# A change to a kernel

A Trainium2 kernel in Tile. Each change is traced through the code before it is run; then its result is given, and at the end why.

## The inputs

From the reference program:

~~~python
D_MODEL = 1024
BATCH = 1
SEQ = 256
DEPTH = 2
CTX_LEN = 256
GRID_W = 64
D_FF = 2816
N_MOD = 9
ROPE_BASE = 10000.0
Q_BLOCK = 128
NEG_INF = -1e30
EPS = 1e-6
SUBLN_EPS = 1e-5
MLA_HEADS = 4
MLA_Q_RANK = 256
MLA_KV_RANK = 128
MLA_NOPE = 64
MLA_ROPE = 32
MLA_V = 64
MLA_SCALE = (MLA_NOPE + MLA_ROPE) ** -0.5
DIFF_HEADS = 4
DIFF_HEAD = 32
DIFF_V = 2 * DIFF_HEAD
DIFF_SCALE = DIFF_HEAD ** -0.5
NA_HEADS = 4
NA_HEAD = 64
NA_ROWS = 8
NA_COLS = 16
NA_SCALE = NA_HEAD ** -0.5
GQA_HEADS = 4
GQA_KV_HEADS = 2
GQA_HEAD = 64
WINDOW = 128
GQA_SCALE = GQA_HEAD ** -0.5
N_BRANCH = 4
BRANCH_W = 256
DIFF_QK_W = DIFF_HEADS * 2 * DIFF_HEAD
DIFF_V_W = DIFF_HEADS * DIFF_V
NA_W = NA_HEADS * NA_HEAD
GQA_Q_W = GQA_HEADS * GQA_HEAD
GQA_KV_W = GQA_KV_HEADS * GQA_HEAD
IN_SIZES = (MLA_Q_RANK, MLA_KV_RANK, MLA_ROPE,
            DIFF_QK_W, DIFF_QK_W, DIFF_V_W,
            NA_W, NA_W, NA_W,
            GQA_Q_W, GQA_KV_W, GQA_KV_W)
IN_COLS = 2464
~~~

The reference program's inputs, by name, type and shape:

~~~text
x: float32 [1, 256, 1024]
c: float32 [1, 1024]
ctx: float32 [1, 256, 1024]
c_ctx: float32 [1024]
w_ada: float32 [2, 1024, 9216]
b_ada: float32 [2, 9216]
norm_ffn1: float32 [2, 1024]
ffn1_w_gu: float32 [2, 1024, 5632]
ffn1_w_down: float32 [2, 2816, 1024]
norm_mix: float32 [2, 1024]
w_in: float32 [2, 1024, 2464]
mla_q_norm: float32 [2, 256]
mla_w_uq: float32 [2, 256, 384]
mla_kv_norm: float32 [2, 128]
mla_w_ukv: float32 [2, 128, 512]
diff_lam: float32 [2, 4, 32]
diff_subln: float32 [2, 64]
na_rpb: float32 [2, 4, 15, 31]
gqa_sink: float32 [2, 4]
w_branch: float32 [2, 4, 256, 1024]
w_gate: float32 [2, 4, 1024, 1024]
b_gate: float32 [2, 4, 1024]
w_out: float32 [2, 1024, 1024]
norm_ffn2: float32 [2, 1024]
ffn2_w_gu: float32 [2, 1024, 5632]
ffn2_w_down: float32 [2, 2816, 1024]
final_norm: float32 [1024]
~~~

## The kernel

This version passes the check below. Parts that the changes do not touch are left out, as marked.

~~~python
import math
from contextlib import ExitStack
import numpy as np
import concourse.bass as bass
import concourse.tile as tile
import concourse.bacc as bacc
from concourse import mybir
from concourse.masks import make_identity
F32 = mybir.dt.float32
F32R = mybir.dt.float32r
I32 = mybir.dt.int32
AF = mybir.ActivationFunctionType
ALU = mybir.AluOpType
AX = mybir.AxisListType
PSUM = bass.MemoryType.PSUM
P = 128
D = 1024
KD = D // P
S = 256
T = 512
FF = 2816
KF = FF // P
DEPTH = 2
NMOD = 9
EPS = 1e-6
SUB_EPS = 1e-5
NEG = -1e30
GRID_W = 64
# ... lines 29 to 40 stand in the diff
def body(nc, tc, es, a):
    pers = es.enter_context(tc.tile_pool(name="pers", bufs=1))
    wp = es.enter_context(tc.tile_pool(name="wp", bufs=5))
    up = es.enter_context(tc.tile_pool(name="up", bufs=8))
    tp = es.enter_context(tc.tile_pool(name="tp", bufs=2))
    psmm = es.enter_context(tc.tile_pool(name="psmm", bufs=4, space=PSUM))
    pss = es.enter_context(tc.tile_pool(name="pss", bufs=2, space=PSUM))
    pst = es.enter_context(tc.tile_pool(name="pst", bufs=1, space=PSUM))
    psa = es.enter_context(tc.tile_pool(name="psa", bufs=1, space=PSUM))
    ident = pers.tile([P, P], F32, name="ident")
    make_identity(nc, ident)
    ones = pers.tile([P, 1], F32, name="ones")
    nc.vector.memset(ones, 1.0)
    blk = pers.tile([P, 2], F32, name="blk")
    nc.vector.memset(blk, 0.0)
    nc.vector.memset(blk[0:64, 0:1], 1.0)
    nc.vector.memset(blk[64:128, 1:2], 1.0)
    par = pers.tile([P, PAR_N], F32, name="par")
    nc.sync.dma_start(par, a["par"])
    def part(name):
        o, shape = PAR[name]
        n = int(np.prod(shape))
        v = par[:, o:o + n]
        if len(shape) == 1:
            return v
        names = "abcd"[:len(shape)]
        return v.rearrange(f"p ({' '.join(names)}) -> p {' '.join(names)}", **{c: d for c, d in zip(names, shape)})
    cpart, gains, gfin, bada, bgate, qng, kvg, subg, sink = [part(n) for n in PAR]
    h = []
    for k in range(KD):
        t = pers.tile([P, T], F32, name=f"h{k}")
# ... lines 72 to 78 stand in the diff
    rev = con[:, 6 * S:6 * S + P]
    sel = con[:, 6 * S + P:6 * S + P + 2]
    nsink = pers.tile([P, DEPTH, 4], F32, name="nsink")
    nc.vector.tensor_scalar(nsink, sink, -1.0, None, op0=ALU.mult)
    dlam = tp.tile([P, DEPTH, 4, 32], F32, name="dlam", tag="nt", bufs=3)
    nc.scalar.dma_start(dlam, a["dlam"])
    nlam = pers.tile([P, DEPTH], F32, name="nlam")
    for l in range(DEPTH):
        lam_init = 0.8 - 0.6 * math.exp(-0.3 * l)
        pr = tp.tile([P, 2, 32], F32, name="pr", tag="small64")
        d2 = dlam[:, l].rearrange("p (a b) d -> p a b d", b=2)
        nc.vector.tensor_mul(pr, d2[:, :, 0, :], d2[:, :, 1, :])
        sm = tp.tile([P, 2], F32, name="sm", tag="sm2")
        nc.vector.tensor_reduce(sm, pr, axis=AX.X, op=ALU.add)
# ... lines 93 to 96 left out
        nc.vector.tensor_scalar(nlam[:, l:l + 1], dd, -lam_init, None, op0=ALU.add)
    subl = pers.tile([P, DEPTH], F32, name="subl")
    for l in range(DEPTH):
        nc.vector.tensor_scalar(subl[:, l:l + 1], subg[:, l:l + 1], 1.0 - (0.8 - 0.6 * math.exp(-0.3 * l)), None, op0=ALU.mult)
    def weights(src, shape):
        n = shape[1] * shape[2]
        raw = wp.tile([P, 1024], F32, name="wraw", tag="wraw", bufs=3)
        rv = raw[:, :n].rearrange("p (k c) -> p k c", k=shape[1])
        nc.sync.dma_start(rv, src)
        hi = wp.tile([P, 1024], F32R, name="whi", tag="whi")
        lo = wp.tile([P, 1024], F32R, name="wlo", tag="wlo")
        nc.scalar.copy(hi[:, :n], raw[:, :n])
        nc.vector.tensor_sub(lo[:, :n], raw[:, :n], hi[:, :n])
        return (hi[:, :n].rearrange("p (k c) -> p k c", k=shape[1]),
                lo[:, :n].rearrange("p (k c) -> p k c", k=shape[1]))
    def mm3(ps, lw, rw, start, stop):
        (lh, ll), (rh, rl) = lw, rw
        nc.tensor.matmul(ps, lh, rh, start=start, stop=False)
        nc.tensor.matmul(ps, lh, rl, start=False, stop=False)
        nc.tensor.matmul(ps, ll, rh, start=False, stop=stop)
    def rsqrt_cols(ps, n, inv, eps):
        v = tp.tile([P, 8], F32, name="rv", tag="rv")
        nc.vector.tensor_scalar(v[:, :n], ps, inv, eps, op0=ALU.mult, op1=ALU.add)
        y = tp.tile([P, 8], F32, name="ry", tag="ry")
        q = tp.tile([P, 8], F32, name="rq", tag="rq")
        nc.vector.tensor_scalar(y[:, :n].bitcast(I32), v[:, :n].bitcast(I32), -0.5, 1597463007.0, op0=ALU.mult, op1=ALU.add)
        for _ in range(3):
            nc.vector.tensor_mul(q[:, :n], y[:, :n], y[:, :n])
# ... lines 125 to 143 stand in the diff
            self.n = {hv: 0 for hv in halves}
        def add(self, k, hv):
            if hv not in self.acc:
                return
            acc = self.acc[hv]
            src = h[k][:, hv[0]:hv[1]]
            if self.n[hv] == 0:
                nc.scalar.activation(acc, src, AF.Square)
            else:
                sq = tp.tile([P, S], F32, name="sq", tag="nt", bufs=3)
                nc.scalar.activation(sq, src, AF.Square)
                nc.vector.tensor_add(acc, acc, sq)
            self.n[hv] += 1
    def new_u():
# ... lines 158 to 206 stand in the diff
        m = mods[(l, i)]
        w = pool.tile([P, D], F32, name="wa", tag="wa", bufs=2)
        nc.sync.dma_start(w, a["wada"][(l * NMOD + i - 2) * KD + t])
        for v in range(2):
            junk = pool.tile([P, D], F32, name="junk", tag="junk", bufs=1)
            nc.vector.scalar_tensor_tensor(junk, w, 1.0, sbc[:, v], op0=ALU.mult, op1=ALU.mult, accum_out=m[:, t, v:v + 1])
    def ada_end(l, i):
        m = mods[(l, i)]
        nc.vector.tensor_add(m, m, bada[:, l, i].unsqueeze(2).to_broadcast([P, KD, 2]))
        if i in (1, 4, 7):
            g = gains[:, {1: 0, 4: 2, 7: 4}[i] + l].unsqueeze(2).to_broadcast([P, KD, 2])
            nc.vector.scalar_tensor_tensor(m, m, 1.0, g, op0=ALU.add, op1=ALU.mult)
        if i in (2, 8):
            nc.vector.tensor_scalar(m, m, 0.5, None, op0=ALU.mult)
    def ada_jobs(l, ids):
        return [(l, i, t) for i in ids for t in range(KD)]
# ... lines 223 to 233 stand in the diff
                    ada_end(l, i)
    def residual(k, ps, hv, off, gate):
        v = 0 if hv == LAT else 1
# ... lines 237 to 243 stand in the diff
            nc.scalar.activation(sg[:, :ntok], pg[:, :ntok], AF.Silu)
            af = fp.tile([P, T], F32, name="af", tag="af", bufs=3)
            nc.vector.tensor_mul(af[:, :ntok], sg[:, :ntok], pu[:, :ntok])
            ah = fp.tile([P, T], F32R, name="ah", tag="ah", bufs=10)
            al = fp.tile([P, T], F32R, name="al", tag="al", bufs=10)
            nc.scalar.copy(ah[:, :ntok], af[:, :ntok])
            nc.vector.tensor_sub(al[:, :ntok], af[:, :ntok], ah[:, :ntok])
# ... lines 251 to 256 stand in the diff
            j = j0
# ... lines 258 to 264 stand in the diff
                    act.append(activate(group[2 * e][1], group[2 * e + 1][1]))
                    jobs.run(2)
                j = 2
            for j in range(j, j1):
                g = pair(j)
                for w_, p_ in g:
                    for k in range(KD):
                        mm3(p_[:, :ntok], wk(w_, k), uk(u, k, 0, ntok), k == 0, k == KD - 1)
                act.append(activate(g[0][1], g[1][1]))
                jobs.run(2)
            nk = j1 - j0
            last = c == len(FF_CHUNKS) - 1
            skew = SKEW if last and len(halves) > 1 else 0
            def down(m, w_, lo, hi):
                ps = psmm.tile([P, 512], F32, name="pd", tag="mm")
                for k in range(nk):
                    mm3(ps[:, :hi - lo], wk(w_, k), (act[k][0][:, lo:hi], act[k][1][:, lo:hi]), k == 0, k == nk - 1)
                return ps
            for m in range(KD - skew):
                ps = down(m, weights(a[wd][l, m, :, j0:j1, :], [P, nk, P]), 0, ntok)
                for hv in halves:
                    residual(m, ps, hv, hv[0], gate)
                    if last:
                        nstats.add(m, hv)
                jobs.run(1)
            if last:
                tail = []
                for m in range(KD - skew, KD):
                    def f(hv, m=m, w_=weights(a[wd][l, m, :, j0:j1, :], [P, nk, P])):
                        residual(m, down(m, w_, *hv), hv, 0, gate)
                        nstats.add(m, hv)
                    tail.append(f)
                finish_phase(tail, nstats, halves, nxt)
# ... lines 298 to 304 stand in the diff
        def tile_(name, tag, bufs, dt=F32):
            return mp.tile([P, T], dt, name=name, tag=tag, bufs=bufs)
        def xt(name="x"):
            return tile_(name, "x", NX)
        def qk(name, dt=F32R):
            return tile_(name, "qk", NQK, dt)
        def mm_psum(name):
            return psmm.tile([P, 512], F32, name=name, tag="mm")
        def proj(tile_id, ntok):
            w_ = weights(a["win"][l, tile_id], [P, KD, P])
            ps = mm_psum("pj")
            for k in range(KD):
                mm3(ps[:, :ntok], wk(w_, k), uk(u, k, 0, ntok), k == 0, k == KD - 1)
            return ps
        def rotate(dst, src, which, rows=(0, P)):
            r0, r1 = rows
            tab = 0 if which == 32 else 2
            sh = tp.tile([P, S], F32, name="sh", tag="nt", bufs=3)
            nc.vector.stream_shuffle(sh[r0:r1], src[r0:r1, :S], SH32 if which == 32 else SH64)
            nc.vector.tensor_mul(sh[r0:r1], sh[r0:r1], rope[r0:r1, tab + 1])
            nc.vector.tensor_mul(dst[r0:r1, :S], src[r0:r1, :S], rope[r0:r1, tab])
            nc.vector.tensor_add(dst[r0:r1, :S], dst[r0:r1, :S], sh[r0:r1])
        def evac(ps, ntok, scale=None, which=0):
# ... lines 328 to 335 left out
        def vtok(src_list, width):
            pv = [mm_psum("pv") for _ in range(4)]
            k0 = 0
            for src, nk in src_list:
                w_ = weights(src, [P, nk, width])
                for kk in range(nk):
                    k = k0 + kk
                    for t in range(4):
                        mm3(pv[t][:, :width], uk(u, k, t * P, (t + 1) * P), wk(w_, kk), k == 0, k == KD - 1)
                k0 += nk
            return pv
# ... lines 347 to 350 left out
        def gate_part(i, part):
            sg = mp.tile([P, 2, T], F32, name="sig", tag="sig", bufs=2)
            for e in range(2):
                m = part * 2 + e
                w_ = weights(a["wgate"][l, i, m], [P, KD, P])
                ps = mm_psum("pgt")
                for k in range(KD):
                    mm3(ps[:, :nq], wk(w_, k), uk(u, k, 0, nq), k == 0, k == KD - 1)
                nc.vector.tensor_scalar(sg[:, e, :nq], ps[:, :nq], bgate[:, l, i, m:m + 1], None, op0=ALU.add)
            nc.scalar.activation(sg[:, :, :nq], sg[:, :, :nq], AF.Sigmoid)
            sigs[(i, part)] = sg
        def merge_part(i, part):
            y, sg = ys[i], sigs.pop((i, part))
            if part % 2 == 0:
                wbs[i] = weights(a["wbr"][l, i, part // 2], [P, 2, 512])
            wb = wbs[i]
            for e in range(2):
                m = part * 2 + e
                ps = mm_psum("pbr")
                c0 = (m % 4) * P
                for k in range(2):
                    mm3(ps[:, :nq], (wb[0][:, k, c0:c0 + P], wb[1][:, k, c0:c0 + P]), (y[k][0][:, :nq], y[k][1][:, :nq]), k == 0, k == 1)
                if i == 0:
                    nc.vector.tensor_mul(merged[:, m, :nq], ps[:, :nq], sg[:, e, :nq])
                else:
                    nc.vector.tensor_mul(sg[:, e, :nq], ps[:, :nq], sg[:, e, :nq])
# ... lines 377 to 404 stand in the diff
            wq = weights(a["wuq"][l], [P, 2, 384])
            for hd in range(4):
                if hd % 2 == 0:
                    pk = mm_psum("pk")
                    mm3(pk, (wkv[0][:, 0, hd * 64:hd * 64 + P], wkv[1][:, 0, hd * 64:hd * 64 + P]), ckn, True, True)
                kt_ = qk("mk", F32)
                r0 = (hd % 2) * 64
                nc.vector.tensor_copy(kt_[0:64], pk[r0:r0 + 64])
                nc.scalar.copy(kt_[64:96], kr[64:96])
                pq = mm_psum("pq")
                for k in range(2):
                    mm3(pq[:96, :nq], (wq[0][:, k, hd * 96:(hd + 1) * 96], wq[1][:, k, hd * 96:(hd + 1) * 96]), (cqn[k][0][:, :nq], cqn[k][1][:, :nq]), k == 0, k == 1)
                qt_ = qk("mq", F32)
                nc.scalar.activation(qt_[:96, :nq], pq[:96, :nq], AF.Copy, scale=MLA_SCALE)
                rotate(qt_, qt_, 32, (64, 96))
                Q["A", hd], K["A", hd] = [qt_[:96]], [kt_[:96]]
# ... lines 421 to 427 left out
        def diff_proj(p, is_q):
            ntok = nq if is_q else T
            x = evac(proj((DQ if is_q else DK) + p, ntok), ntok, DIFF_SCALE if is_q else None, 32)
            xh, xl = tile_("xh", "xs", 4, F32R), tile_("xl", "xs", 4, F32R)
            nc.scalar.copy(xh[:, :ntok], x[:, :ntok])
            nc.vector.tensor_sub(xl[:, :ntok], x[:, :ntok], xh[:, :ntok])
            DX[p, is_q] = (xh, xl)
        def diff_stack(hd):
            for n in range(2):
                r = (hd % 2) * 64 + n * 32
                for is_q, which in ((False, (0, 1, 0)), (True, (0, 0, 1))):
                    ntok = nq if is_q else T
                    t_ = qk("ds")
                    for b, w_ in enumerate(which):
                        nc.gpsimd.dma_start(t_[b * 32:(b + 1) * 32, :ntok], DX[hd // 2, is_q][w_][r:r + 32, :ntok])
# ... lines 443 to 451 stand in the diff
            if scale is not None:
                nc.scalar.activation(t_[r0:r0 + 64, :nq], src[r0:r0 + 64, :nq], AF.Copy, scale=scale)
                nc.vector.scalar_tensor_tensor(t_[r1:r1 + 64, :nq], src[r0:r0 + 64, :nq], scale, t_[r0:r0 + 64, :nq], op0=ALU.mult, op1=ALU.subtract)
            else:
                nc.scalar.copy(t_[r0:r0 + 64, :nq], src[r0:r0 + 64, :nq])
                nc.vector.tensor_sub(t_[r1:r1 + 64, :nq], src[r0:r0 + 64, :nq], t_[r0:r0 + 64, :nq])
            return [t_, t_]
        def stack_k(src, r0):
            kh, kl = qk("kh"), qk("kl")
            r1 = 64 - r0
            nc.scalar.copy(kh[r0:r0 + 64], src[r0:r0 + 64])
            nc.vector.tensor_sub(kl[r0:r0 + 64], src[r0:r0 + 64], kh[r0:r0 + 64])
            for t_ in (kh, kl):
                nc.gpsimd.dma_start(t_[r1:r1 + 64], t_[r0:r0 + 64])
# ... lines 466 to 490 left out
        bias = {}
        def na_bias(hd):
            b_ = mp.tile([P, 2, S], F32, name="nab", tag="nab", bufs=1)
# ... lines 494 to 502 left out
        class Unit:
            def __init__(self, br, hd, hv, qt):
                self.br, self.hd, self.hv, self.qt = br, hd, hv, qt
                self.k0 = 0 if hv == LAT else S
                self.nkey = T - self.k0
            def score(self):
# ... lines 509 to 511 left out
                for n in range(2 if br == "B" else 1):
# ... lines 513 to 515 left out
                    qs, ks = Q[key], K[key]
# ... lines 517 to 550 left out
            def turn(self):
                kt = self.nkey // P
                tps = pst.tile([P, 4, P], F32, name="tps", tag="t")
# ... lines 554 to 558 left out
        def values(units):
# ... lines 560 to 563 left out
            for b in range(kt):
                for un in units:
                    nc.tensor.matmul(av[un.qt * 64:(un.qt + 1) * 64], V[br](u0.k0 // P + b, hd), un.pT[:, b], start=b == 0, stop=b == kt - 1)
            if hd % 2 == 0 and hv == LAT:
                yf[br] = xt("yf")
            r0 = (hd % 2) * 64
            for un in units:
                nc.vector.tensor_copy(yf[br][r0:r0 + 64, hv[0] + un.qt * P:hv[0] + (un.qt + 1) * P], av[un.qt * 64:(un.qt + 1) * 64])
        def finish_pair(br, p):
            y = yf.pop(br)
# ... lines 574 to 595 stand in the diff
        def M(i, p):
# ... lines 597 to 605 stand in the diff
            "B3": [lambda: na_proj(0), G(1, 0)],
            "C0": [M(1, 0), lambda: na_proj(1), lambda: na_bias(1)],
            "C1": [G(1, 1), M(1, 1), lambda: na_bias(2)],
            "C2": [G(1, 2), M(1, 2), lambda: na_bias(3)],
            "C3": [G(1, 3), M(1, 3), g_k, lambda: g_q(0)],
            "D0": [G(2, 0), M(2, 0), lambda: g_q(1)],
            "D1": [G(2, 1), M(2, 1)],
            "D2": [G(2, 2), M(2, 2)],
            "D3": [G(2, 3), M(2, 3), G(3, 0)],
        }
        units = [Unit(br, hd, hv, qt) for br in "ABCD" for hd in range(4) for hv in qh for qt in range(2)]
        per = 2 * len(qh)
        units[0].score()
        for n, un in enumerate(units):
# ... lines 620 to 664 left out
        tail = []
        for m in range(KD - skew, KD):
            def f(hv, m=m, w_=weights(a["wout"][l, m], [P, KD, P])):
                residual(m, out_mm(w_, *hv), hv, 0, gate)
                nstats.add(m, hv)
            tail.append(f)
        finish_phase(tail, nstats, qh, nxt)
        return nstats
    both = (LAT, CTX)
    stats = Stats(both)
    for k in range(KD):
        for hv in both:
            stats.add(k, hv)
    def first_opening(stats, nrm, pair, fp):
        st = fp.tile([P, KD, 32], F32, name="st", tag="st", bufs=1)
        nc.vector.memset(st, 0.0)
        nc.scalar.activation(st[:, :, 0:2], cpart, AF.Silu)
        A, B = nrm.A, nrm.B
        group = []
# ... lines 684 to 690 stand in the diff
                nc.sync.dma_start(w, a["wada0"][f, :, 2 * n:2 * n + 2])
                for z in range(2):
# ... lines 693 to 701 stand in the diff
            for i in range(2):
                nc.tensor.matmul(pb[:, 2 * i:2 * i + 2], ev[:, i * P:(i + 1) * P], sel, start=True, stop=True)
# ... lines 704 to 718 stand in the diff
    nrm = norm(0, 1)
# ... lines 720 to 726 stand in the diff
                    return [(weights(a["wgu1"][0, j, e], [P, KD, P]), psmm.tile([P, 512], F32, name="pgu", tag="mm")) for e in range(2)]
                def opening(stats=stats, nrm=nrm, fp=fp):
# ... lines 729 to 750 stand in the diff
        nc.sync.dma_start(a["out_0_dram"][k], t)
PAR_SHAPES = [("cpart", (KD, 2)), ("gains", (6, KD)), ("gfin", (KD,)), ("bada", (DEPTH, NMOD, KD)), ("bgate", (DEPTH, 4, KD)), ("qng", (DEPTH, 2)),
              ("kvg", (DEPTH, 1)), ("subg", (DEPTH,)), ("sink", (DEPTH, 4))]
PAR, PAR_N = {}, 0
for _n, _s in PAR_SHAPES:
    PAR[_n] = (PAR_N, _s)
    PAR_N += int(np.prod(_s))
CON_N = 6 * S + P + 2
NX, NQK, NY, NP, NPT = 4, 9, 3, 2, 3
NBW = 127
def layout(i):
    f = {k: np.asarray(v) for k, v in i.items()}
    o = {}
    z = np.zeros
    def kmaj(w, ncol):
        *lead, K, C = w.shape
        n = len(lead)
        w = w.reshape(*lead, K // P, P, C // ncol, ncol)
        return w.transpose(*range(n), n + 2, n + 1, n, n + 3)
    o["hT"] = np.concatenate([f["x"][0], f["ctx"][0]], 0).T.reshape(KD, P, T)
    o["cc"] = np.broadcast_to(np.stack([f["c"][0], f["c_ctx"]])[None], (P, 2, D))
    o["wada"] = f["w_ada"].transpose(0, 2, 1).reshape(DEPTH * NMOD * KD, P, D)[2 * KD:]
    o["wada0"] = f["w_ada"][0, :, :2 * D].reshape(KD, P, 2, KD, P).transpose(3, 1, 0, 2, 4).reshape(KD, P, KD, 2 * P)
    o["bada"] = f["b_ada"].reshape(DEPTH, NMOD, KD, P).transpose(3, 0, 1, 2)
    o["gains"] = np.concatenate([f["norm_ffn1"], f["norm_mix"], f["norm_ffn2"]], 0).reshape(6, KD, P).transpose(2, 0, 1)
    o["gfin"] = f["final_norm"].reshape(KD, P).T
    for n in "12":
        w = f[f"ffn{n}_w_gu"].reshape(DEPTH, D, 2, FF).transpose(0, 2, 1, 3)
        o["wgu" + n] = kmaj(w, P).transpose(0, 2, 1, 3, 4, 5)
# ... lines 780 to 786 stand in the diff
    o["wukv"] = kv.transpose(0, 1, 3, 2, 4).reshape(DEPTH, P, 1, 512)
    o["qng"] = f["mla_q_norm"].reshape(DEPTH, 2, P).transpose(2, 0, 1)
    o["kvg"] = f["mla_kv_norm"].reshape(DEPTH, 1, P).transpose(2, 0, 1)
    o["subg"] = np.concatenate([f["diff_subln"]] * 2, 1).T
    o["dlam"] = np.broadcast_to(f["diff_lam"][None], (P, DEPTH, 4, 32))
    o["sink"] = np.broadcast_to(f["gqa_sink"][None], (P, DEPTH, 4))
    o["rpb"] = np.pad(f["na_rpb"], ((0, 0), (0, 0), (0, 0), (48, 48)))
    wb = f["w_branch"].reshape(DEPTH, 4, 4, 64, D)
    wb = np.concatenate([wb[:, :3], wb[:, 3:][:, :, [0, 2, 1, 3]]], 1).reshape(DEPTH, 4, 256, D)
    o["wbr"] = kmaj(wb, 512)
    o["wgate"] = kmaj(f["w_gate"], P)
    o["bgate"] = f["b_gate"].reshape(DEPTH, 4, KD, P).transpose(3, 0, 1, 2)
    o["wout"] = kmaj(f["w_out"], P)
    t = np.arange(S)
    pos = np.stack([t // GRID_W, t % GRID_W]).astype(np.float32)
    def tables(dim):
        half = dim // 2
        fr = np.power(np.float32(10000.0), -np.arange(0, half, 2, dtype=np.float32) / np.float32(half)).astype(np.float32)
        c, s = z((P, S), np.float32), z((P, S), np.float32)
        for p in range(P):
            r = p % dim
            ax, w = r // half, r % half
            ang = pos[ax] * fr[w % (half // 2)]
            c[p] = np.cos(ang)
            s[p] = np.sin(ang) if w >= half // 2 else -np.sin(ang)
        return c, s
    o["rope"] = np.stack([*tables(32), *tables(64)], 1)
    q, k = np.arange(P)[:, None], np.arange(P)[None, :]
    o["gmask"] = np.stack([np.where(k <= q, 0.0, NEG), np.where(k >= q, 0.0, NEG)], 1).astype(np.float32)
    qc, kc = (np.arange(P) % GRID_W)[:, None], (np.arange(S) % GRID_W)[None, :]
    cs = np.clip(qc - 8, 0, GRID_W - 16)
    o["nmask"] = np.where((kc >= cs) & (kc < cs + 16), 0.0, NEG).astype(np.float32)[(P - 1 - np.arange(P)) ^ 64]
    o["rev"] = np.eye(P, dtype=np.float32)[(P - 1 - np.arange(P)) ^ 64]
    o["cpart"] = np.stack([f["c"][0], f["c_ctx"]]).reshape(2, KD, P).transpose(2, 1, 0)
    o["par"] = np.concatenate([o.pop(n).reshape(P, -1) for n in PAR], 1)
    sel = (np.arange(P)[:, None] % 32 == np.arange(2)[None]).astype(np.float32)
    o["con"] = np.concatenate([o.pop(n).reshape(P, -1) for n in ("rope", "gmask", "nmask", "rev")] + [sel], 1)
    return {k_: np.ascontiguousarray(v) for k_, v in o.items()}
def build(arrays):
    nc = bacc.Bacc("TRN2", target_bir_lowering=False, num_devices=1)
    aps = {}
    for n, v in arrays.items():
        aps[n] = nc.dram_tensor(n, v.shape, mybir.dt.from_np(v.dtype), kind="ExternalInput").ap()
    aps["out_0_dram"] = nc.dram_tensor("out_0_dram", (KD, P, S), F32, kind="ExternalOutput").ap()
    with tile.TileContext(nc) as tc, ExitStack() as es:
        body(nc, tc, es, aps)
    return nc
def kernel(**inputs):
# ... lines 835 to 838 left out
    o = np.asarray(r.results[0]["out_0_dram"])
    return np.ascontiguousarray(o.reshape(D, S).T).reshape(1, S, D)
~~~

## The check

Each version is built for the chip and then run in the instruction-level simulator with its race detector on. The run must end, and the outputs must be finite and agree with the reference within bounds. A version can fail by a data race, a semaphore race, a deadlock, NaN or inf, wrong values, a read of memory that it has not written, or a refusal by the build. The simulator fills memory that was never written with NaN and refuses most reads of bytes that still belong to an earlier tile. Tile gives a tile its slot at its first write; tiles of one tag take their slots in the order in which the code first writes them, while other ready work may be reordered; a deadlock over slots is found when the kernel is built.

## Change 1, to the kernel above

~~~diff
--- before.py
+++ after.py
@@ -29,12 +29,12 @@
 MLA_SCALE = (64 + 32) ** -0.5
 DIFF_SCALE = 32 ** -0.5
 Q8 = 64 ** -0.5
-WIN_TILES = [list(range(0, 128)), list(range(128, 256)), list(range(256, 384)), list(range(384, 416)) * 4,
+WIN_TILES = [list(range(0, 128)), list(range(128, 256)), list(range(256, 384)),
              list(range(416, 544)), list(range(544, 672)), list(range(672, 800)), list(range(800, 928)),
              list(range(1184, 1312)), list(range(1312, 1440)), list(range(1440, 1568)), list(range(1568, 1696)),
              list(range(1952, 2016)) + list(range(2080, 2144)), list(range(2016, 2080)) + list(range(2144, 2208)),
              list(range(2208, 2336))]
-CQ, CKV, KR, DQ, DK, NQ, NK, GQ, GK = 0, 2, 3, 4, 6, 8, 10, 12, 14
+CQ, CKV, DQ, DK, NQ, NK, GQ, GK = 0, 2, 3, 5, 7, 9, 11, 13
 FF_CHUNKS = [(0, 8), (8, 16), (16, 22)]
 LAT = (0, S)
 CTX = (S, T)
@@ -72,7 +72,6 @@
         nc.scalar.dma_start(t, a["hT"][k])
         h.append(t)
     con = pers.tile([P, CON_N], F32, name="con")
-    nc.scalar.dma_start(con, a["con"])
     rope = con[:, 0:4 * S].rearrange("p (a b) -> p a b", a=4)
     gmask = con[:, 4 * S:5 * S].rearrange("p (a b) -> p a b", a=2)
     nmask = con[:, 5 * S:6 * S]
@@ -125,19 +124,20 @@
             nc.vector.scalar_tensor_tensor(q[:, :n], q[:, :n], -0.5, v[:, :n], op0=ALU.mult, op1=ALU.mult)
             nc.vector.scalar_tensor_tensor(y[:, :n], q[:, :n], 1.5, y[:, :n], op0=ALU.add, op1=ALU.mult)
         return y
-    def rms(acc, ntok, dim, eps, heads=1):
-        nt = ntok // P
-        ps1 = pss.tile([P, 512], F32, name="ps1", tag="s")
-        for t in range(nt):
-            nc.tensor.matmul(ps1[:, t * heads:(t + 1) * heads], acc[:, t * P:(t + 1) * P], ones if heads == 1 else blk, start=True, stop=True)
-        y = rsqrt_cols(ps1[:, :nt * heads], nt * heads, 1.0 / dim, eps)
-        ps2 = pss.tile([P, 512], F32, name="ps2", tag="s")
-        for t in range(nt):
-            w = P // heads
+    def rms_cols(acc, ntok, dim, eps, heads=1):
+        n = ntok // P * heads
+        ps = pss.tile([P, 512], F32, name="ps1", tag="s")
+        for t in range(ntok // P):
+            nc.tensor.matmul(ps[:, t * heads:(t + 1) * heads], acc[:, t * P:(t + 1) * P], ones if heads == 1 else blk, start=True, stop=True)
+        return rsqrt_cols(ps[:, :n], n, 1.0 / dim, eps)
+    def rms_rows(y, ntok, heads=1):
+        ps = pss.tile([P, 512], F32, name="ps2", tag="s")
+        w = P // heads
+        for t in range(ntok // P):
             for e in range(heads):
                 c = t * heads + e
-                nc.tensor.matmul(ps2[e * w:(e + 1) * w, t * P:(t + 1) * P], y[:, c:c + 1].to_broadcast([P, w]), ident, start=True, stop=True)
-        return ps2
+                nc.tensor.matmul(ps[e * w:(e + 1) * w, t * P:(t + 1) * P], y[:, c:c + 1].to_broadcast([P, w]), ident, start=True, stop=True)
+        return ps
     class Stats:
         def __init__(self, halves):
             self.acc = {hv: tp.tile([P, S], F32, name="acc", tag=f"acc{hv[0]}", bufs=1) for hv in halves}
@@ -158,49 +158,70 @@
         return [(up.tile([P, T], F32R, name="uh", tag="uh"), up.tile([P, T], F32R, name="ul", tag="ul")) for _ in range(KD)]
     class Norm:
         def __init__(self, A, B):
-            self.A, self.B, self.u, self.ps, self.next = A, B, None, {}, {LAT: 0, CTX: 0}
-        def begin(self, stats, hv):
+            self.A, self.B, self.u, self.y, self.ps, self.next = A, B, None, {}, {}, {LAT: 0, CTX: 0}
+        def cols(self, stats, hv):
             if self.u is None:
                 self.u = new_u()
-            self.ps[hv] = rms(stats.acc[hv], S, D, EPS)
+            self.y[hv] = rms_cols(stats.acc[hv], S, D, EPS)
+        def rows(self, hv):
+            self.ps[hv] = rms_rows(self.y[hv], S)
         def step(self, hv, n=1):
             v = 0 if hv == LAT else 1
             for k in range(self.next[hv], min(KD, self.next[hv] + n)):
                 t = tp.tile([P, S], F32, name="nt", tag="nt", bufs=3)
                 nc.vector.tensor_mul(t, h[k][:, hv[0]:hv[1]], self.ps[hv][:, :S])
-                nc.vector.tensor_scalar(t, t, self.A[:, k, v:v + 1], self.B[:, k, v:v + 1], op0=ALU.mult, op1=ALU.add)
+                sc, sh = self.A[:, k, v:v + 1], self.B[:, k, v:v + 1]
+                if k % 2:
+                    nc.scalar.activation(t, t, AF.Identity, bias=sh, scale=sc)
+                else:
+                    nc.vector.tensor_scalar(t, t, sc, sh, op0=ALU.mult, op1=ALU.add)
                 uh, ul = self.u[k]
                 nc.scalar.copy(uh[:, hv[0]:hv[1]], t)
                 nc.vector.tensor_sub(ul[:, hv[0]:hv[1]], t, uh[:, hv[0]:hv[1]])
             self.next[hv] += n
+        def rest(self, stats, hv, between):
+            between[0]()
+            self.cols(stats, hv)
+            between[1]()
+            self.rows(hv)
+            self.step(hv, 2)
+            between[2]()
+            self.step(hv, 3)
+            between[3]()
+            self.step(hv, 3)
     def finish_phase(tail, stats, halves, nxt):
-        for z, hv in enumerate(halves):
-            for n, f in enumerate(tail):
-                f(hv)
-                if z and nxt is not None:
-                    nxt.step(halves[0], 2)
-            if nxt is not None:
-                nxt.begin(stats, hv)
-                if hv == halves[-1]:
-                    for x in halves:
-                        nxt.step(x, KD)
+        for f in tail:
+            f(halves[0])
+        if nxt is None:
+            return
+        if len(halves) == 1:
+            nxt.rest(stats, halves[0], [lambda: None] * 4)
+        else:
+            nxt.rest(stats, halves[0], [lambda f=f: f(halves[1]) for f in tail])
     def uk(u, k, lo, hi):
         return (u[k][0][:, lo:hi], u[k][1][:, lo:hi])
     def wk(w, k):
         return (w[0][:, k], w[1][:, k])
-    def first_products(u, halves, group):
-        for hv in halves:
-            for k in range(KD):
+    def first_products(nrm, stats, halves, group, between=None):
+        def part(hv, ks):
+            for k in ks:
                 for w_, p_, hs in group:
                     if hv in hs:
-                        mm3(p_[:, hv[0]:hv[1]], wk(w_, k), uk(u, k, *hv), k == 0, k == KD - 1)
+                        mm3(p_[:, hv[0]:hv[1]], wk(w_, k), uk(nrm.u, k, *hv), k == 0, k == KD - 1)
+        if len(halves) == 1:
+            part(halves[0], range(KD))
+            return
+        nrm.rest(stats, halves[1], [lambda ks=ks: part(halves[0], ks) for ks in (range(0, 3), range(3, 6), range(6, 7), range(7, 8))])
+        if between is not None:
+            between()
+        part(halves[1], range(KD))
     mods = {}
     for l in range(DEPTH):
         for i in range(NMOD):
             mods[(l, i)] = pers.tile([P, KD, 2], F32, name=f"mod{l}_{i}")
     def ada_prepare(pool):
         sbc = pool.tile([P, 2, D], F32, name="sbc", bufs=1)
-        nc.scalar.dma_start(sbc, a["cc"])
+        nc.sync.dma_start(sbc, a["cc"])
         nc.scalar.activation(sbc, sbc, AF.Silu)
         return sbc
     def ada_tile(l, i, t, pool, sbc):
@@ -223,11 +244,13 @@
     class Jobs:
         def __init__(self, todo, pool):
             self.todo, self.rate, self.due, self.pool = todo, len(todo) / 60, 0.0, pool
-            self.sbc = ada_prepare(pool) if todo else None
+            self.sbc = None
         def run(self, slots):
             self.due += slots * self.rate
             while self.todo and self.due >= 1:
                 self.due -= 1
+                if self.sbc is None:
+                    self.sbc = ada_prepare(self.pool)
                 l, i, t = self.todo.pop(0)
                 ada_tile(l, i, t, self.pool, self.sbc)
                 if t == KD - 1:
@@ -237,7 +260,7 @@
         nc.vector.scalar_tensor_tensor(h[k][:, hv[0]:hv[1]], ps[:, off:off + S], gate[:, k, v:v + 1], h[k][:, hv[0]:hv[1]],
                                        op0=ALU.mult, op1=ALU.add)
     SKEW = 4
-    def ffn(l, u, gate, wgu, wd, halves, nxt, jobs, fp, opening=None):
+    def ffn(l, nrm, stats, gate, wgu, wd, halves, nxt, jobs, fp, opening=None):
         ntok = S * len(halves)
         def activate(pg, pu):
             sg = fp.tile([P, T], F32, name="sg", tag="sg", bufs=2)
@@ -251,6 +274,7 @@
             return ah, al
         def pair(j):
             return [(weights(a[wgu][l, j, e], [P, KD, P]), psmm.tile([P, 512], F32, name="pgu", tag="mm")) for e in range(2)]
+        u = nrm.u
         nstats = Stats(halves)
         for c, (j0, j1) in enumerate(FF_CHUNKS):
             act = []
@@ -258,7 +282,7 @@
             if c == 0:
                 if opening is None:
                     group = pair(0) + pair(1)
-                    first_products(u, halves, [(w_, p_, halves) for w_, p_ in group])
+                    first_products(nrm, stats, halves, [(w_, p_, halves) for w_, p_ in group])
                 else:
                     group = opening()
                 for e in range(2):
@@ -298,7 +322,8 @@
         return nstats
     SH32 = list(range(8, 16)) + list(range(0, 8)) + list(range(24, 32)) + list(range(16, 24))
     SH64 = list(range(16, 32)) + list(range(0, 16))
-    def mix(l, u, gate, qh, nxt, mp):
+    def mix(l, nrm, stats, gate, qh, nxt, mp):
+        u = nrm.u
         nq = S * len(qh)
         lam_init = 0.8 - 0.6 * math.exp(-0.3 * l)
         both = (LAT, CTX)
@@ -377,28 +402,33 @@
                     nc.gpsimd.tensor_add(merged[:, m, :nq], merged[:, m, :nq], sg[:, e, :nq])
         Q, K, V = {}, {}, {}
         ML = {}
-        def latent_norm(pss_, ntok, g, dim):
-            cfs = []
-            acc = xt("cacc")
-            for n, ps in enumerate(pss_):
-                cf = xt("cf")
-                nc.scalar.copy(cf[:, :ntok], ps[:, :ntok])
-                if n == 0:
-                    nc.vector.tensor_mul(acc[:, :ntok], cf[:, :ntok], cf[:, :ntok])
-                else:
-                    sq = xt("csq")
-                    nc.vector.tensor_mul(sq[:, :ntok], cf[:, :ntok], cf[:, :ntok])
-                    nc.vector.tensor_add(acc[:, :ntok], acc[:, :ntok], sq[:, :ntok])
-                cfs.append(cf)
-            ps2 = rms(acc, ntok, dim, EPS)
-            out = []
-            for n, cf in enumerate(cfs):
-                nc.vector.scalar_tensor_tensor(cf[:, :ntok], ps2[:, :ntok], g[:, l, n:n + 1], cf[:, :ntok], op0=ALU.mult, op1=ALU.mult)
-                ch, cl = tile_("ch", "yh", NY, F32R), tile_("cl", "yl", NY, F32R)
-                nc.scalar.copy(ch[:, :ntok], cf[:, :ntok])
-                nc.vector.tensor_sub(cl[:, :ntok], cf[:, :ntok], ch[:, :ntok])
-                out.append((ch, cl))
-            return out
+        class LatentNorm:
+            def __init__(self, pss_, ntok, g, dim):
+                self.ntok, self.g = ntok, g
+                self.cfs = []
+                acc = xt("cacc")
+                for n, ps in enumerate(pss_):
+                    cf = xt("cf")
+                    nc.scalar.copy(cf[:, :ntok], ps[:, :ntok])
+                    if n == 0:
+                        nc.scalar.activation(acc[:, :ntok], ps[:, :ntok], AF.Square)
+                    else:
+                        sq = xt("csq")
+                        nc.scalar.activation(sq[:, :ntok], ps[:, :ntok], AF.Square)
+                        nc.vector.tensor_add(acc[:, :ntok], acc[:, :ntok], sq[:, :ntok])
+                    self.cfs.append(cf)
+                self.y = rms_cols(acc, ntok, dim, EPS)
+            def out(self):
+                ntok = self.ntok
+                ps2 = rms_rows(self.y, ntok)
+                out = []
+                for n, cf in enumerate(self.cfs):
+                    nc.vector.scalar_tensor_tensor(cf[:, :ntok], ps2[:, :ntok], self.g[:, l, n:n + 1], cf[:, :ntok], op0=ALU.mult, op1=ALU.mult)
+                    ch, cl = tile_("ch", "yh", NY, F32R), tile_("cl", "yl", NY, F32R)
+                    nc.scalar.copy(ch[:, :ntok], cf[:, :ntok])
+                    nc.vector.tensor_sub(cl[:, :ntok], cf[:, :ntok], ch[:, :ntok])
+                    out.append((ch, cl))
+                return out
         def mla_up():
             ckn, cqn, kr = ML["ckn"], ML["cqn"], ML["kr"]
             wkv = weights(a["wukv"][l], [P, 1, 512])
@@ -443,9 +473,20 @@
                     (Q if is_q else K)["B", hd, n] = [t_[:96]]
         def diff_v():
             dv = mp.tile([P, 4, 256], F32, name="vt", tag="vt", bufs=2)
-            for t, ps in enumerate(vtok([(a["wdv"][l, b], 4) for b in range(2)], 256)):
+            krt = mp.tile([P, 4, 32], F32, name="krt", tag="nab", bufs=1)
+            for t, ps in enumerate(vtok([(a["wdv"][l, :, k0:k1], k1 - k0) for k0, k1 in ((0, 3), (3, 6), (6, 8))], 288)):
                 nc.scalar.copy(dv[:, t], ps[:, :256])
+                nc.scalar.copy(krt[:, t], ps[:, 256:288])
             V["B"] = lambda t, hd: dv[:, t, hd * 64:(hd + 1) * 64]
+            ML["krt"] = krt
+        def rotary_key():
+            tps = pst.tile([P, 4, P], F32, name="tps", tag="t")
+            for t in range(4):
+                nc.tensor.transpose(tps[0:32, t], ML["krt"][:, t], ident)
+            kr = xt("kr")
+            nc.vector.tensor_copy(kr[64:96], tps[0:32].rearrange("p a b -> p (a b)"))
+            rotate(kr, kr, 32, (64, 96))
+            ML["kr"] = kr
         def stack_q(src, r0, scale):
             t_ = qk("sq")
             r1 = 64 - r0
@@ -574,22 +615,27 @@
             if br == "B":
                 sq = xt("ysq")
                 nc.vector.tensor_mul(sq[:, :nq], y[:, :nq], y[:, :nq])
-                ps2 = rms(sq, nq, 64, SUB_EPS, heads=2)
+                ps2 = rms_rows(rms_cols(sq, nq, 64, SUB_EPS, heads=2), nq, heads=2)
                 nc.vector.scalar_tensor_tensor(y[:, :nq], ps2[:, :nq], subl[:, l:l + 1], y[:, :nq], op0=ALU.mult, op1=ALU.mult)
             yh, yl = tile_("yh", "yh", NY, F32R), tile_("yl", "yl", NY, F32R)
             nc.scalar.copy(yh[:, :nq], y[:, :nq])
             nc.vector.tensor_sub(yl[:, :nq], y[:, :nq], yh[:, :nq])
             ys.setdefault("ABCD".index(br), []).append((yh, yl))
-        opens = [(t_, weights(a["win"][l, t_], [P, KD, P]), mm_psum("pj")) for t_ in (CKV, CQ, CQ + 1, KR)]
-        first_products(u, both, [(w_, p_, qh if t_ in (CQ, CQ + 1) else both) for t_, w_, p_ in opens])
-        pckv, pcq0, pcq1, pkr = [o[2] for o in opens]
-        ML["ckn"] = latent_norm([pckv], T, kvg, 128)[0]
-        ML["cqn"] = latent_norm([pcq0, pcq1], nq, qng, 256)
-        kr = xt("kr")
-        nc.scalar.copy(kr[64:96], pkr[64:96])
-        rotate(kr, kr, 32, (64, 96))
-        ML["kr"] = kr
-        gate_part(0, 0)
+        opens = [(t_, weights(a["win"][l, t_], [P, KD, P]), mm_psum("pj")) for t_ in (CKV, CQ, CQ + 1)]
+        first_products(nrm, stats, both, [(w_, p_, qh if t_ != CKV else both) for t_, w_, p_ in opens],
+                       None if len(qh) > 1 else lambda: gate_part(0, 0))
+        pckv, pcq0, pcq1 = [o[2] for o in opens]
+        if len(qh) > 1:
+            n_kv, n_q = LatentNorm([pckv], T, kvg, 128), LatentNorm([pcq0, pcq1], nq, qng, 256)
+        else:
+            n_q, n_kv = LatentNorm([pcq0, pcq1], nq, qng, 256), LatentNorm([pckv], T, kvg, 128)
+        diff_v()
+        ML["ckn"] = n_kv.out()[0]
+        ML["cqn"] = n_q.out()
+        if len(qh) > 1:
+            gate_part(0, 0)
+        rotary_key()
+        gate_part(0, 1)
         mla_up()
         def G(i, p):
             return lambda: gate_part(i, p)
@@ -597,9 +643,9 @@
             return lambda: merge_part(i, p)
         fills = {
             "A0": [lambda: diff_proj(0, False), lambda: diff_proj(0, True)],
-            "A1": [diff_v, lambda: diff_stack(0)],
-            "A2": [lambda: diff_proj(1, False)],
-            "A3": [lambda: diff_proj(1, True), lambda: diff_stack(1), G(0, 1)],
+            "A1": [lambda: diff_proj(1, False), lambda: diff_stack(0)],
+            "A2": [lambda: diff_proj(1, True)],
+            "A3": [lambda: diff_stack(1), ],
             "B0": [M(0, 0), G(0, 2), M(0, 1), lambda: diff_stack(2)],
             "B1": [M(0, 2), G(0, 3), M(0, 3), lambda: diff_stack(3)],
             "B2": [ng_v, lambda: na_bias(0)],
@@ -684,7 +730,7 @@
         def products(f):
             for w_, p_ in group:
                 mm3(p_, wk(w_, f), uk(nrm.u, f, 0, T), f == 0, f == KD - 1)
-        for f in range(KD):
+        def ada(f):
             pa = pst.tile([P, 2 * P], F32, name="pa", tag="t")
             for n in range(4):
                 w = fp.tile([P, 2, 2 * P], F32, name="w0", tag="ah" if n % 2 else "al", bufs=10)
@@ -693,9 +739,6 @@
                     kk = 2 * n + z
                     g = kk % 4
                     nc.tensor.matmul(pa[g * 32:(g + 1) * 32], st[:, kk], w[:, z], start=kk < 4, stop=kk >= 4)
-            if f == 0:
-                for hv in both:
-                    nrm.begin(stats, hv)
             ev = fp.tile([P, 2 * P], F32, name="ev", tag="sg", bufs=2)
             nc.vector.tensor_copy(ev, pa)
             pb = psa.tile([P, 4], F32, name="pb", tag="av")
@@ -704,15 +747,23 @@
             nc.vector.tensor_scalar(B[:, f], pb[:, 0:2], bada[:, 0, 0, f:f + 1], None, op0=ALU.add)
             nc.vector.tensor_scalar(A[:, f], pb[:, 2:4], bada[:, 0, 1, f:f + 1], 1.0, op0=ALU.add, op1=ALU.add)
             nc.vector.tensor_scalar(A[:, f], A[:, f], gains[:, 0, f:f + 1], None, op0=ALU.mult)
+        for f in range(2):
+            ada(f)
+        for hv in both:
+            nrm.cols(stats, hv)
+        ada(2)
+        group += pair(0)
+        ada(3)
+        group += pair(1)
+        for hv in both:
+            nrm.rows(hv)
+        for f in range(KD):
             for hv in both:
                 nrm.step(hv)
-            if f in (1, 3):
-                group += pair(f // 2)
-            if f == 3:
-                for z in range(4):
-                    products(z)
-            elif f > 3:
-                products(f)
+            if f + 4 < KD:
+                ada(f + 4)
+            products(f)
+        nc.sync.dma_start(con, a["con"])
         return group
     def norm(l, i):
         return Norm(mods[(l, i)], mods[(l, i - 1)])
@@ -720,7 +771,7 @@
     for l in range(DEPTH):
         last = l == DEPTH - 1
         hs = (LAT,) if last else both
-        with tc.tile_pool(name=f"f1_{l}", bufs=1) as fp:
+        with tc.tile_pool(name=f"f1_{l}", bufs=1, reuse_waits="tile") as fp:
             jobs, opening = Jobs(ada_jobs(0, range(2, NMOD)) if l == 0 else [], fp), None
             if l == 0:
                 def pair0(j):
@@ -729,22 +780,22 @@
                     return first_opening(stats, nrm, pair0, fp)
                 nrm.u = new_u()
             nxt = norm(l, 4)
-            stats = ffn(l, nrm.u, mods[(l, 2)], "wgu1", "wd1", both, nxt, jobs, fp, opening)
+            stats = ffn(l, nrm, stats, mods[(l, 2)], "wgu1", "wd1", both, nxt, jobs, fp, opening)
             assert not jobs.todo
         nrm = nxt
-        with tc.tile_pool(name=f"mx_{l}", bufs=1) as mp:
+        with tc.tile_pool(name=f"mx_{l}", bufs=1, reuse_waits="tile") as mp:
             nxt = norm(l, 7)
-            stats = mix(l, nrm.u, mods[(l, 5)], hs, nxt, mp)
+            stats = mix(l, nrm, stats, mods[(l, 5)], hs, nxt, mp)
         nrm = nxt
-        with tc.tile_pool(name=f"f2_{l}", bufs=1) as fp:
+        with tc.tile_pool(name=f"f2_{l}", bufs=1, reuse_waits="tile") as fp:
             jobs, nxt = Jobs([] if last else ada_jobs(l + 1, range(NMOD)), fp), None
             if not last:
                 nxt = norm(l + 1, 1)
-            stats = ffn(l, nrm.u, mods[(l, 8)], "wgu2", "wd2", hs, nxt, jobs, fp)
+            stats = ffn(l, nrm, stats, mods[(l, 8)], "wgu2", "wd2", hs, nxt, jobs, fp)
             assert not jobs.todo
         nrm = nxt
     op = es.enter_context(tc.tile_pool(name="op", bufs=3))
-    ps = rms(stats.acc[LAT], S, D, EPS)
+    ps = rms_rows(rms_cols(stats.acc[LAT], S, D, EPS), S)
     for k in range(KD):
         t = op.tile([P, S], F32, name="ot", tag="ot")
         nc.vector.scalar_tensor_tensor(t, h[k][:, :S], gfin[:, k:k + 1], ps[:, :S], op0=ALU.mult, op1=ALU.mult)
@@ -780,7 +831,7 @@
         o["wd" + n] = kmaj(f[f"ffn{n}_w_down"], P)
     win = f["w_in"]
     o["win"] = np.stack([kmaj(win[:, :, c], P)[:, 0] for c in WIN_TILES], 1)
-    o["wdv"] = win[:, :, 928:1184].reshape(DEPTH, 2, 4, P, 256).transpose(0, 1, 3, 2, 4)
+    o["wdv"] = np.concatenate([win[:, :, 928:1184], win[:, :, 384:416]], 2).reshape(DEPTH, KD, P, 288).transpose(0, 2, 1, 3)
     o["wngv"] = np.concatenate([win[:, :, 1696:1952], win[:, :, 2336:2464]], 2).reshape(DEPTH, 4, 2, P, 384).transpose(0, 1, 3, 2, 4)
     o["wuq"] = f["mla_w_uq"].reshape(DEPTH, 2, P, 384).transpose(0, 2, 1, 3)
     kv = f["mla_w_ukv"].reshape(DEPTH, P, 4, 2, 64)
~~~

### Trace

1. The hunks, in order.
   - WIN_TILES loses the four-fold KR tile, and the index constants shift (DQ 3, DK 5, NQ 7, NK 9, GQ 11, GK 13).
   - The load of `con` leaves the start of `body`.
   - `rms` is split into `rms_cols` and `rms_rows`; both use `pss` tag "s", 2 buffers.
   - Norm gains `cols`, `rows` and `rest`, and odd k uses ScalarE. `finish_phase` and `first_products` are re-interleaved.
   - `ada_prepare` loads on sync, and Jobs prepares lazily.
   - `ffn` and `mix` take `nrm` and `stats`.
   - `latent_norm` becomes class LatentNorm, on tag "x" (NX = 4) and tag "s".
   - `diff_v` widens to 288 columns and makes `krt` on tag "nab"; `rotary_key` transposes it through `pst`.
   - The opening of `mix` and its fills change.
   - `first_opening` is reordered and ends with the load of `con`. Pools get `reuse_waits="tile"`. The final norm and the `wdv` layout change.

2. WIN_TILES now has 3 + 4 + 4 + 3 = 14 entries. CQ is 0 and 1, CKV 2, DQ 3 and 4, DK 5 and 6, NQ 7 and 8, NK 9 and 10, GQ 11 and 12, GK 13. The constants match, and `o["win"]` is stacked from the same list.

3. Who writes `con` before its first read? The views are `sel = con[:, 6 * S + P:6 * S + P + 2]` (columns 1664 and 1665), rope, gmask, nmask and rev. The only printed load is now `nc.sync.dma_start(con, a["con"])` before `return group`. Trip f = 0 of `ada` issues `nc.tensor.matmul(pb[:, 2 * i:2 * i + 2], ev[:, i * P:(i + 1) * P], sel, ...)`. All eight calls, `ada(0)` to `ada(7)`, stand before the load. PAR holds no `sel`, so no other line fills these columns. The eight trips therefore read an unwritten operand, and its values would pass through `pb` into A and B. This is a definite read before write, and it would show where the kernel runs.

4. Do the new Norm operands hold? In `rest`, `cols` writes `y`, `rows` writes `ps`, and steps 2 + 3 + 3 cover k = 0..7. `activation(t, t, AF.Identity, bias=sh, scale=sc)` takes [P, 1] pointers, which the Trainium skill's ScalarE page allows for scale and bias. With both halves, `finish_phase` supplies four closures, since SKEW is 4 in `ffn`; the definition of `skew` in `mix` is left out. With one half it passes four no-ops. In `first_products`, the LAT products cover k 0–2, 3–5, 6 and 7 while CTX is normalised, and the CTX products follow `rest`. Each half's columns of `uh` and `ul` precede their products in the code.

5. Do the old statistics survive the new `Stats(halves)` in `ffn`? Its acc tag has one buffer, but the first write comes in `nstats.add`, in the last chunk. `first_products` reads the old acc well before. That order closes it.

6. `first_opening`: `cols` for LAT and CTX takes two tag "s" buffers; each frees when `rsqrt_cols` has read it, so the two `rows` tiles follow. `pair(0)` and `pair(1)` fill the four "mm" buffers. Step f needs A[:, f], and ada runs four ahead: `ada(0..3)` precede the loop and trip 3 issues `ada(7)`. Apart from `sel`, the order holds.

7. LatentNorm on tag "x" with four slots, for layer 0, where qh is both halves. The code builds `LatentNorm([pckv], T, kvg, 128), LatentNorm([pcq0, pcq1], nq, qng, 256)` before any `out()`. First writes by hand:
   - kv: cacc takes slot 0, cf_kv slot 1. `rms_cols` reads cacc, and slot 0 frees.
   - q, n = 0: cf0 and cacc_q take slots 2 and 3, in either order.
   - q, n = 1: cf1 takes slot 0.
   - q, n = 1: csq needs a fifth live tile.

8. Can a slot free up for csq? cacc_q is read by `nc.vector.tensor_add(acc..., acc..., sq...)`, which needs csq. cf0 and cf1 are kept in `self.cfs` until `n_q.out()`. cf_kv is kept until `n_kv.out()`, whose instructions stand later in the code.

9. Could the scheduler bring `n_kv.out()` forward and free cf_kv? Its first step, `rms_rows(self.y, ntok)`, writes a `ps2` tile of tag "s". The tag "s" order here is ps1 of kv, ps1 of q, ps2 of kv. Tiles of one tag are first written in code order, so ps2 of kv follows the first write of ps1 of q. That write is the matmul over acc_q, after the `tensor_add` that needs csq. The chain closes: csq waits for cf_kv, cf_kv for ps2 of kv, ps2 of kv for ps1 of q, ps1 of q for csq. NX stays `4` in the constants line, which no hunk touches.

10. Did the earlier code meet this? There `latent_norm([pckv], ...)` ran to its end, including the reads of cf_kv, before the q call, whose peak is cacc, cf, cf, csq: four. In the last layer the new code builds q first: csq and cacc free after `rms_cols`, then kv needs two beside cf0 and cf1, again four. Only the branch `len(qh) > 1` exceeds four, and layer 0 takes it.

11. `diff_v`: the shape [P, 3, 288] is 864 columns, under the 1024 of raw; the last run is [P, 2, 288]. The PSUM width 288 is under 512. Host rows are (P, KD, 288), matching `a["wdv"][l, :, k0:k1]`. `krt` is [P, 4, 32], consumed in `rotary_key` before `na_bias(0)` writes on "nab". The transposes put 32 rows in `tps[0:32]`, and the copy to `kr[64:96]` is a legal 32-row start. These close.

12. `gate_part(0, 0)` and `gate_part(0, 1)` use both "sig" buffers; M(0, 0) frees one before G(0, 2) takes it. Removing G(0, 1) from A3 matches. The builder behaviour behind `reuse_waits="tile"` is not shown.

13. Ranking. Two faults stand: `sel` read before its load (step 3) and the slot cycle of layer 0's `mix` (steps 7 to 9). The second depends only on the count of four and the code order of two tags, holds on every schedule, and is found at build, before the simulator meets the unwritten operand. The forecast is a deadlock over slots, with the early read next in line if the builder stops on it sooner.

Verdict before the run: it deadlocks (chance of passing: 2 in 100).

### Result

The version deadlocked.

~~~text
DeadlockException: Deadlock detected!
Tile csq_3633 (needed by I-3634, InstActivation from kernel.py::417) is waiting for a slot of tag 'x' of pool 'mx_0' (bufs=4); all of that tag's slots are held by cacc_3627, cf_3605, cf_3628, cf_3631.
Tile nab_5875 (needed by I-5876, InstDMACopy from kernel.py::539) is waiting for a slot of tag 'nab' (without tag= or offset=, a tile's tag is its name) of pool 'mx_0' (bufs=1); all of that tag's slots are held by nab_5359.
Tile whi_4393 (needed by I-4395, InstTensorCopy from kernel.py::107) is waiting for a slot of tag 'whi' (without tag= or offset=, a tile's tag is its name) of pool 'wp' (bufs=5); all of that tag's slots are held by whi_3954, whi_3960, whi_4082, whi_4168, whi_4249.
Tile wraw_4726 (needed by I-4727, InstDMACopy from kernel.py::104) is waiting for a slot of tag 'wraw' (without tag= or offset=, a tile's tag is its name) of pool 'wp' (bufs=3); all of that tag's slots are held by wraw_4391, wraw_4631, wraw_4694.
If the tiles on a line above must be live at the same time, raise bufs= for their tag or give some of them another tag.
  line 888, in kernel: nc = build(arrays)
  line 882, in build: with tile.TileContext(nc) as tc, ExitStack() as es:
~~~

## Trying a fix

Steps 7 to 9 found this cycle: `csq_3633` waits on tag 'x' while `cacc_3627`, `cf_3628`, `cf_3631` (q) and `cf_3605` (kv) hold its four slots. Building q first needs no space. Step 3's unwritten `sel` is loaded before `ada(0)`, keeping the large load late.

~~~diff
--- before.py
+++ after.py
@@ -626,8 +626,5 @@
                        None if len(qh) > 1 else lambda: gate_part(0, 0))
         pckv, pcq0, pcq1 = [o[2] for o in opens]
-        if len(qh) > 1:
-            n_kv, n_q = LatentNorm([pckv], T, kvg, 128), LatentNorm([pcq0, pcq1], nq, qng, 256)
-        else:
-            n_q, n_kv = LatentNorm([pcq0, pcq1], nq, qng, 256), LatentNorm([pckv], T, kvg, 128)
+        n_q, n_kv = LatentNorm([pcq0, pcq1], nq, qng, 256), LatentNorm([pckv], T, kvg, 128)
         diff_v()
         ML["ckn"] = n_kv.out()[0]
@@ -748,4 +745,5 @@
             nc.vector.tensor_scalar(A[:, f], pb[:, 2:4], bada[:, 0, 1, f:f + 1], 1.0, op0=ALU.add, op1=ALU.add)
             nc.vector.tensor_scalar(A[:, f], A[:, f], gains[:, 0, f:f + 1], None, op0=ALU.mult)
+        nc.sync.dma_start(sel, a["con"][:, 6 * S + P:6 * S + P + 2])
         for f in range(2):
             ada(f)
@@ -764,5 +762,5 @@
                 ada(f + 4)
             products(f)
-        nc.sync.dma_start(con, a["con"])
+        nc.sync.dma_start(con[:, :6 * S + P], a["con"][:, :6 * S + P])
         return group
     def norm(l, i):
~~~

With q first, `csq` is the fourth tile; `csq` and the q `cacc` free before kv takes two, so the peak is four. The two loads cover all of `con` without overlap, and `sel` precedes its matmuls. Neither edit adds space. The main risk is a hidden fault: a second slot cycle around the reordered fills on tags 'x', 'xs' and 'qk', whose helpers are partly left out, or the behaviour of `reuse_waits="tile"`. Chance of passing: 77 in 100.

The patched version passed the check.

The pass confirms that both faults are gone together; neither hunk ran alone, and the patched version was not run on a chip. The patch cures the fault. It gives up only the kv-first order of layer 0's latent norms; the split and both interleavings stay, and all of `con` but two columns still loads late. By the printed lines, the one-slot tag "nab", of equal tile size and not yet in use there, could have held `csq` instead; no run tried it.

## Why change 1 failed

The rule that decides is that tiles of one tag are first written in code order. It comes from the check's statement, and it keeps `n_kv.out()`, through its "s" tile, behind the q norm that it would unblock. Before the change, `latent_norm([pckv], T, kvg, 128)` had every read of its `cf` in the code before the q call.

The second fault is separate: bytes must be written ahead of their first read in the code, as the load at the start of `body` did for `con`.

On a chip. The build stops while the instructions are being ordered, so no program exists and nothing reaches a chip.

The trace in hindsight. Steps 7 to 9 decided it, and their conclusions hold. Step 7 is loose on order only: in both norms the copy into the first `cf` stands before the first write of `cacc`, so `cf` takes its slot first, and the count of five is the same.

The early read of `sel` in step 3 was not reached in the failing version, because the build stopped first. The patched version loads `sel` before `ada(0)`, so the runs do not show that fault by itself; it follows from the code.

For step 12's doubt, the patched version keeps `reuse_waits="tile"` and passes, though what the option does remains unshown. Step 4 left `skew` in `mix` open, its lines being left out.

To carry over. When a routine that ran to its end is split into a start and a later finish, and two starts now precede the first finish, recount the live tiles of each tag for every branch order. Then check whether the finish that frees a slot waits, directly or through a tile of another tag whose first write comes later in the code, for the write that is blocked.
